# A change to a kernel

A Trainium2 kernel in Tile. Each change is traced through the code before it is run; then its result is given, and at the end why.

## The inputs

From the reference program:

~~~python
D_MODEL = 2048
BATCH = 1
SEQ = 256
DEPTH = 1
EPS = 1e-6
NEG = -1e30
Q_BLOCK = 128
MLA_HEADS = 8
MLA_Q_LORA = 512
MLA_KV_LORA = 256
MLA_NOPE = 128
MLA_ROPE = 64
MLA_V = 128
ROPE_THETA = 10000.0
NSA_HEADS = 16
NSA_GROUPS = 2
NSA_HPG = NSA_HEADS // NSA_GROUPS
NSA_DK = 64
CMP_LEN = 32
CMP_STRIDE = 16
CMP_HIDDEN = 128
SLC_LEN = 64
SLC_TOPK = 16
WINDOW = 512
FORCE_SCORE = 1e4
MIX_WIDTH = MLA_HEADS * MLA_V + NSA_HEADS * NSA_DK
IN_SIZES = (MLA_Q_LORA, MLA_KV_LORA, MLA_ROPE, NSA_HEADS * NSA_DK) + (NSA_GROUPS * NSA_DK,) * 6 + (3 * NSA_HEADS,)
IN_COLS = sum(IN_SIZES)
D_FF = -(-8 * D_MODEL // (3 * 256)) * 256
kernel_name = 'hybrid_mla_nsa_parallel_heads'
_drawn_inputs = setup_inputs
def setup_inputs(seed: int = 0) -> dict:
    key = jax.random.key(seed)
    ks = jax.random.split(key, 24)
    f32 = jnp.float32
    def nrm(k, shape, fan_in):
        return jax.random.normal(k, shape, f32) * (fan_in ** -0.5)
    def gain(k, shape):
        return 1.0 + 0.01 * jax.random.normal(k, shape, f32)
    L = DEPTH
    return {
        'x': jax.random.normal(ks[0], (BATCH, SEQ, D_MODEL), f32),
        'attn_norm_g': gain(ks[1], (L, D_MODEL)),
        'w_in': nrm(ks[2], (L, D_MODEL, IN_COLS), D_MODEL),
        'mla_q_norm_g': gain(ks[3], (L, MLA_Q_LORA)),
        'mla_kv_norm_g': gain(ks[4], (L, MLA_KV_LORA)),
        'w_uq': nrm(ks[5], (L, MLA_Q_LORA, MLA_HEADS * (MLA_NOPE + MLA_ROPE)), MLA_Q_LORA),
        'w_uk': nrm(ks[6], (L, MLA_KV_LORA, MLA_HEADS * MLA_NOPE), MLA_KV_LORA),
        'w_uv': nrm(ks[7], (L, MLA_KV_LORA, MLA_HEADS * MLA_V), MLA_KV_LORA),
        'cmp_pos_k': 0.1 * jax.random.normal(ks[8], (L, CMP_LEN, NSA_DK), f32),
        'cmp_pos_v': 0.1 * jax.random.normal(ks[9], (L, CMP_LEN, NSA_DK), f32),
        'w_cmp_k1': nrm(ks[10], (L, CMP_LEN * NSA_DK, CMP_HIDDEN), CMP_LEN * NSA_DK),
        'w_cmp_k2': nrm(ks[11], (L, CMP_HIDDEN, NSA_DK), CMP_HIDDEN),
        'w_cmp_v1': nrm(ks[12], (L, CMP_LEN * NSA_DK, CMP_HIDDEN), CMP_LEN * NSA_DK),
        'w_cmp_v2': nrm(ks[13], (L, CMP_HIDDEN, NSA_DK), CMP_HIDDEN),
        'w_o': nrm(ks[14], (L, MIX_WIDTH, D_MODEL), MIX_WIDTH),
        'ffn_norm_g': gain(ks[15], (L, D_MODEL)),
        'w_gate': nrm(ks[16], (L, D_MODEL, D_FF), D_MODEL),
        'w_up': nrm(ks[17], (L, D_MODEL, D_FF), D_MODEL),
        'w_down': nrm(ks[18], (L, D_FF, D_MODEL), D_FF),
        'final_norm_g': gain(ks[19], (D_MODEL,)),
    }
def setup_inputs(seed=0):
    import zlib
    import numpy as np
    out = dict(_drawn_inputs(seed))
    spreads = {}
    factors = {'attn_norm_g': 8.0,
     'mla_q_norm_g': 8.0,
     'mla_kv_norm_g': 8.0,
     'cmp_pos_k': 8.0,
     'ffn_norm_g': 30.265,
     'final_norm_g': 33.868,
     'cmp_pos_v': 8.0}
    for name, (base, spread) in spreads.items():
        noise = np.random.default_rng([zlib.crc32(name.encode()), seed]).standard_normal(out[name].shape)
        drawn = base * np.exp(spread * noise) if base else spread * noise
        out[name] = jnp.asarray(drawn.astype(out[name].dtype))
    for name, factor in factors.items():
        out[name] = (out[name] * factor).astype(out[name].dtype)
    return out
~~~

## The kernel

This version passes the check below.

~~~python
from contextlib import ExitStack
import numpy as np
import concourse.bass as bass
import concourse.tile as tile
from concourse import mybir
from concourse._compat import with_exitstack
F32 = mybir.dt.float32
F32R = mybir.dt.float32r
BF16 = mybir.dt.bfloat16
AF = mybir.ActivationFunctionType
ALU = mybir.AluOpType
AX = mybir.AxisListType
P = 128
S = 256
D = 2048
KD = D // P
FF = 5632
NF = FF // P
NFH = NF // 2
EPS = 1e-6
NEG = -1e30
C_Q, C_KV, C_KR, C_NQ = 0, 512, 768, 832
C_KC, C_VC, C_KS, C_VS, C_KW, C_VW, C_G = 1856, 1984, 2112, 2240, 2368, 2496, 2624
G1W = 880
KSW = 544
MLA_SCALE = 192.0 ** -0.5
NSA_SCALE = 0.125
def program():
    s = [("w", ("g1", k)) for k in range(KD)]
    def w(*keys):
        return [("w", k) for k in keys]
    def A(name, i):
        return [(name, i, 0), (name, i, 1)]
    s += [("rb0",)] + w(("q", 0, 0)) + [("gates",)] + w(("q", 0, 1), ("w1k", 0), ("q", 1, 0))
    s += [("rope_k",)] + w(("w1k", 1), ("q", 1, 1), ("w1v", 0), ("cq", 0, 0))
    s += [("ck",)] + w(("w1v", 1), ("cq", 0, 1))
    extra = [A("cq", 1), A("cq", 2), A("cq", 3), A("ckv", 0), A("ckv", 1), [("uk", 0)],
             [("uk", 1), ("uv", 0), ("uv", 1)], [("uq", 0), ("uq", 1), ("uq", 2)],
             [("woN", 0, 0), ("uq", 3), ("woN", 0, 1)]]
    after = {(0, 3): [("cv",)], (3, 0): [("ssq", "q")], (3, 2): [("rb", "q")],
             (5, 0): [("ssq", "kv")], (5, 1): [("rb", "kv")], (8, 0): [("rope", 0), ("rope", 1)]}
    for p in range(9):
        d = (A("q", p + 2) if p + 2 < 8 else []) + extra[p]
        if p < 8:
            s += [("qk", p, 0)]
        if p > 1:
            s += [("pvc", p - 2)]
        for i, k in enumerate(d):
            s += w(k) + after.get((p, i), [])
            if i == 0 and p > 0:
                s += [("t", p - 1, 0)]
            if i == 1:
                if p < 8:
                    s += [("qk", p, 1)]
                if p > 0:
                    s += [("pv", p - 1, 0), ("t", p - 1, 1), ("tc", p - 1)]
            if i == 2 and p > 0:
                s += [("pv", p - 1, 1)]
    s += [("mqk", 0), ("pvc", 7)]
    extra = [[("woN", 0, 2), ("woN", 0, 3)]]
    for dg in range(1, 4):
        extra += [([("uq", 3 + dg)] if dg < 3 else []) + [("woN", dg, 0), ("woN", dg, 1)],
                  [("woN", dg, 2), ("woN", dg, 3)]]
    for m in range(1, 8):
        d = extra[m - 1]
        s += [("mqk", m)] + w(d[0]) + [("mt", m - 1)] + w(*d[1:]) + [("mpv", m - 1)]
    s += [("mt", 7)] + w(("woM", 0, 0)) + [("mpv", 7)] + w(("woM", 0, 1), ("woM", 0, 2), ("woM", 0, 3))
    for dg in range(1, 4):
        s += w(("woM", dg, 0), ("woM", dg, 1)) + [("tp", dg - 1)] + w(("woM", dg, 2), ("woM", dg, 3))
    for h in range(2):
        for f in range(h * NFH, (h + 1) * NFH):
            if f == 0:
                s += w(("gate", 0, 0), ("up", 0, 0)) + [("tp", 3)] + w(("gate", 1, 0), ("up", 1, 0))
                s += [("rb2",)] + w(("gate", 0, 1), ("up", 0, 1), ("gate", 1, 1), ("up", 1, 1))
            elif f > 1:
                s += w(*A("gate", f), *A("up", f))
        s += [("w", ("down", h, dg, j)) for dg in range(4) for j in range(NFH // 2)]
    return s
def plan():
    return [k[1] for k in program() if k[0] == "w"]
def width(key):
    return G1W if key[0] == "g1" else 1024
class Stream:
    DMA_AHEAD = 3
    SPLIT_AHEAD = 2
    def __init__(self, nc, pool, order, src):
        self.nc, self.pool, self.order, self.src = nc, pool, order, src
        self.raw, self.done = {}, {}
        self.nd = self.ns = self.nu = 0
        self.cuts = {0: (0, 368, G1W)}
        self.apart = {}
    def _dma(self, upto):
        while self.nd < min(upto, len(self.order)):
            i = self.nd
            w = width(self.order[i])
            t = self.pool.tile([P, 1024], F32, tag="wraw", name=f"wraw{i}", bufs=self.DMA_AHEAD)
            cut = self.cuts.get(i, (0, w))
            for c0, c1 in zip(cut, cut[1:]):
                self.nc.sync.dma_start(t[:, c0:c1], self.src(i)[:, c0:c1])
            self.raw[i] = t
            self.nd += 1
    def _split(self, upto):
        nc = self.nc
        while self.ns < min(upto, len(self.order)):
            i = self.ns
            self._dma(i + 1)
            raw = self.raw.pop(i)
            if self.order[i][0] in ("w1k", "w1v"):
                self.done[i] = raw
            else:
                w = width(self.order[i])
                if i in self.apart:
                    hi, lo = (self.apart[i].tile([P, 1024], F32R, name=f"w{n}{i}") for n in ("hi", "lo"))
                else:
                    hi, lo = (self.pool.tile([P, 1024], F32R, tag=f"w{n}", name=f"w{n}{i}", bufs=3)
                              for n in ("hi", "lo"))
                cut = self.cuts.get(i, (0, w))
                for c0, c1 in zip(cut, cut[1:]):
                    nc.scalar.copy(hi[:, c0:c1], raw[:, c0:c1])
                    nc.vector.tensor_sub(lo[:, c0:c1], raw[:, c0:c1], hi[:, c0:c1].bitcast(F32))
                self.done[i] = (hi, lo)
            self.ns += 1
    def get(self, key):
        i = self.nu
        assert self.order[i] == key, (self.order[i], key)
        self.nu += 1
        self._dma(i + self.DMA_AHEAD)
        self._split(i + self.SPLIT_AHEAD)
        return self.done.pop(i)
@with_exitstack
def layer_kernel(ctx: ExitStack, tc: tile.TileContext, a: dict, out: bass.AP):
    nc = tc.nc
    order = plan()
    i_w = [i for i, k in enumerate(order) if k[0] != "g1"][0]
    def wsrc(i):
        return a["g1"][i] if i < i_w else a["w"][i - i_w]
    cp = ctx.enter_context(tc.tile_pool(name="consts", bufs=1))
    wp = ctx.enter_context(tc.tile_pool(name="weights", bufs=1))
    W = Stream(nc, wp, order, wsrc)
    gcols = cp.tile([P, 38], F32, name="gcols")
    identb = cp.tile([P, P], BF16, name="identb")
    maskb = cp.tile([P, 2, P], BF16, name="maskb")
    cst1 = cp.tile([P, 544], F32, name="cst1")
    ident, maskf, w2 = cst1[:, 0:128], cst1[:, 128:256], cst1[:, 256:384]
    VM = cst1[:, 384:448].rearrange("p (t h c) -> p t h c", t=2, h=2)
    VV = cst1[:, 448:512].rearrange("p (t h c) -> p t h c", t=2, h=2)
    posk, posv = cst1[:, 512:528], cst1[:, 528:544]
    cst2 = cp.tile([P, 640], F32, name="cst2")
    perm, cosT, sinT = cst2[:, 0:128], cst2[:, 128:384], cst2[:, 384:640]
    dummy = cp.tile([P, 2], F32, name="dummy")
    half = cp.tile([P, 2], F32, name="half")
    ones = cp.tile([P, 1], F32, name="ones")
    x = cp.tile([P, 2, D], F32, name="x")
    RB = cp.tile([P, S], F32, name="RB")
    RBq = cp.tile([P, S], F32, name="RBq")
    RBkv = cp.tile([P, S], F32, name="RBkv")
    rstd = cp.tile([P, 4, 2], F32, name="rstd")
    ssq = cp.tile([P, 2, 2, 4], F32, name="ssq")
    gates = cp.tile([P, 2, 48], F32, name="gates")
    oT = cp.tile([P, 16, 2, S], F32R, name="oT")
    nc.gpsimd.memset(half, -0.5)
    nc.gpsimd.memset(ones, 1.0)
    nc.sync.dma_start(gcols, a["gcols"])
    nc.scalar.activation(dummy, half, AF.Exp)
    def rms_rstd(dst, ss, n):
        nc.vector.tensor_scalar(dst, ss, 1.0 / n, EPS, op0=ALU.mult, op1=ALU.add)
        nc.gpsimd.tensor_tensor(dst, dst, half, op=ALU.pow)
    def bcast_rows(dst, col, ps):
        for t in range(2):
            nc.tensor.transpose(ps[:, t * P:(t + 1) * P], col[:, t:t + 1].to_broadcast([P, P]), ident)
        nc.scalar.copy(dst, ps[:, 0:S])
    def mmA(ps, hi, lo, act, start, stop):
        nc.tensor.matmul(ps[0:hi.shape[1], :], hi, act, start=start, stop=False)
        nc.tensor.matmul(ps[0:hi.shape[1], 0:S], lo, act[:, 0, :], start=False, stop=stop)
    def mm3(ps, hi, lo, act, start, stop):
        nc.tensor.matmul(ps, hi, act[:, 0, :], start=start, stop=False)
        nc.tensor.matmul(ps, hi, act[:, 1, :], start=False, stop=False)
        nc.tensor.matmul(ps, lo, act[:, 0, :], start=False, stop=stop)
    ps = ctx.enter_context(tc.tile_pool(name="ps", bufs=1, space=bass.MemoryType.PSUM))
    def bank(tag, name):
        return ps.tile([P, 512], F32, tag=tag, name=name, bufs=2 if tag in ("ds", "PT") else 1)
    def bank2(name):
        return ps.tile([P, 2, 512], F32, tag="S1", name=name)
    ctx.enter_context(tc.manual_schedule(engines={mybir.EngineType.PE}))
    steps = iter(program())
    att = ctx.enter_context(ExitStack())
    hp = ctx.enter_context(tc.tile_pool(name="hT", bufs=1))
    ap = att.enter_context(tc.tile_pool(name="att", bufs=1))
    def square_sum(t, i):
        sq = ap.tile([P, 512], F32, tag="scr", name="sq", bufs=3)
        nc.scalar.activation(sq, x[:, t, i * 512:(i + 1) * 512], AF.Square, accum_out=ssq[:, 0, t, i:i + 1])
    def evac(pt, rb, name, rows=P, tag="u"):
        u = ap.tile([P, S], F32, tag=tag, name=f"u_{name}", bufs=2 if tag == "u" else 1)
        nc.vector.tensor_mul(u[:rows], pt[:rows, 0:S], rb[:rows])
        return u
    def evac2(pt, rb, name):
        u = ap.tile([P, 2, S], F32, tag="scr", name=f"u_{name}", bufs=3)
        nc.vector.tensor_mul(u, pt.rearrange("p (a c) -> p a c", a=2), rb[:, None, :].to_broadcast([P, 2, S]))
        return u
    hT = hp.tile([P, KD, 2, S], F32R, tag="big", name="hT")
    KS = [ap.tile([P, KSW], F32R, name=f"KS{g}") for g in range(2)]
    KA = [ap.tile([P, KSW], F32R, name=f"KA{g}") for g in range(2)]
    ps_k = [bank("ds", "ps_kc"), bank("ds", "ps_vc"), bank("S0", "ps_krg")]
    s1 = bank2("ps_kskw")
    ps_k += [s1[:, 0, :], s1[:, 1, :]]
    ps_v = [bank("PT", "ps_v0"), bank("PT", "ps_v1")]
    cols = [(0, 128), (128, 256), (256, 368), (368, 496), (496, 624)]
    def after(dst):
        nc.gpsimd.tensor_copy(dst, lo[:, 0:1].bitcast(F32))
    xcs = {}
    for k in range(KD):
        if k in (0, 1, 6, 10):
            c0 = (k + 3) // 4 * 4 if k < 6 else k + 2
            t = xcs[c0] = ap.tile([P, 4, S], F32, tag="xt", name=f"xt{c0}", bufs=2)
            if k == 0:
                nc.sync.dma_start(t[:, 0:1, :], a["xT"][:, 0:1, :])
                W._dma(1)
                nc.sync.dma_start(t[:, 1:4, :], a["xT"][:, 1:4, :])
            else:
                after(t[:, 0, 0:1])
                nc.sync.dma_start(t, a["xT"][:, c0:c0 + 4, :])
        xc = xcs[k - k % 4]
        if k == 3:
            after(cst1[:, 0:1])
            nc.sync.dma_start(cst1, a["c1"])
        if k in (5, 7, 9, 11):
            i = (k - 5) // 2
            t, xs = i // 2, slice(i % 2 * 1024, i % 2 * 1024 + 1024)
            after(x[:, t, xs.start:xs.start + 1])
            nc.sync.dma_start(x[:, t, xs], a["x"][:, t, xs])
        if k == 13:
            after(cst2[:, 0:1])
            nc.sync.dma_start(cst2, a["c2"])
        if k == 14:
            nc.vector.tensor_copy(identb, ident)
            nc.vector.tensor_copy(maskb, maskf[:, None, :].to_broadcast([P, 2, P]))
            for g in range(2):
                nc.gpsimd.dma_start(KA[g][64:70, :], a["augk"])
            for t in range(2):
                for i in range(4):
                    square_sum(t, i)
            nc.vector.tensor_reduce(ssq[:, 1, :, 0], ssq[:, 0, :, :], axis=AX.X, op=ALU.add)
            rms_rstd(rstd[:, 0, :], ssq[:, 1, :, 0], D)
        nc.scalar.activation(hT[:, k, 0, :], xc[:, k % 4, :], AF.Copy, scale=gcols[:, k:k + 1])
        nc.vector.scalar_tensor_tensor(hT[:, k, 1, :], xc[:, k % 4, :], gcols[:, k:k + 1],
                                       hT[:, k, 0, :].bitcast(F32), op0=ALU.mult, op1=ALU.subtract)
        assert next(steps) == ("w", ("g1", k))
        hi, lo = W.get(("g1", k))
        st, sp = k == 0, k == KD - 1
        for pt, (c0, c1) in zip(ps_k, cols):
            mm3(pt[0:c1 - c0, 0:S], hi[:, c0:c1], lo[:, c0:c1], hT[:, k], st, sp)
        for t in range(2):
            h_, l_ = hT[:, k, 0, t * P:(t + 1) * P], hT[:, k, 1, t * P:(t + 1) * P]
            nc.tensor.matmul(ps_v[t][:, 0:S], h_, hi[:, 624:880], start=st, stop=False)
            nc.tensor.matmul(ps_v[t][:, 0:S], h_, lo[:, 624:880], start=False, stop=False)
            nc.tensor.matmul(ps_v[t][:, 0:S], l_, hi[:, 624:880], start=False, stop=sp)
    assert next(steps) == ("rb0",)
    bcast_rows(RB, rstd[:, 0, :], bank("O", "ps_rb"))
    kc = evac(ps_k[0], RB, "kc")
    vc = evac(ps_k[1], RB, "vc")
    krg = evac(ps_k[2], RB, "krg", rows=112, tag="krg")
    def blocks_of(src, pos, name):
        t = ap.tile([P, 768], F32, tag="e", name=f"bl_{name}", bufs=4)
        bl = t[:, 0:512].rearrange("p (j g c) -> p j g c", j=16, g=2)
        k2 = t[:, 512:768].rearrange("p (g m) -> p g m", g=2)
        nc.gpsimd.memset(t[:, 0:512], 0.0)
        for g in range(2):
            for l in range(2):
                nc.scalar.copy(k2[64 * l:64 * l + 64, g, :], src[64 * g:64 * g + 64, l:S:2])
        for g in range(2):
            for j in (0, 8):
                nc.gpsimd.tensor_tensor(bl[:, j:j + 8, g, 0:15],
                                        k2[:, g, j:j + 120].rearrange("p (c l) -> p l c", l=8),
                                        pos[:, j:j + 8, None].to_broadcast([P, 8, 15]), op=ALU.add)
        return bl
    def put_keys(u, off, name):
        khi = ap.tile([P, S], F32R, tag="kh", name=f"kh_{name}")
        nc.scalar.copy(khi, u)
        kv = [t.rearrange("p (a c) -> p a c", a=2)[:, :, off:off + P] for t in KS]
        ka = [t.rearrange("p (a c) -> p a c", a=2)[:, :, off:off + P] for t in KA]
        for g in range(2):
            r = slice(64 * g, 64 * g + 64)
            hv = khi[r].bitcast(F32).rearrange("p (a c) -> p a c", a=2)
            uv = u[r].rearrange("p (a c) -> p a c", a=2)
            nc.vector.tensor_copy(kv[g][0:64], hv)
            nc.scalar.copy(kv[g][64:128], hv)
            nc.vector.tensor_sub(ka[g][0:64], uv, hv)
    bl = {"k": blocks_of(kc, posk, "k"), "v": blocks_of(vc, posv, "v")}
    put_keys(evac(ps_k[3], RB, "ks"), 0, "ks")
    put_keys(evac(ps_k[4], RB, "kw"), P, "kw")
    VH = ap.tile([P, 2, 4, 2, 64], F32R, name="VH")
    VL = ap.tile([P, 2, 4, 2, 64], F32R, name="VL")
    for t in range(2):
        vf = ap.tile([P, S], F32, tag="u", name=f"vf{t}", bufs=2)
        nc.vector.tensor_scalar(vf, ps_v[t][:, 0:S], rstd[:, 0, t:t + 1], None, op0=ALU.mult)
        vf4 = vf.rearrange("p (b c) -> p b c", b=4)
        nc.scalar.copy(VH[:, t, :, 0, :], vf4)
        nc.scalar.copy(VH[:, t, :, 1, :], VH[:, t, :, 0, :].bitcast(F32))
        nc.vector.tensor_sub(VL[:, t, :, 0, :], vf4, VH[:, t, :, 0, :].bitcast(F32))
        nc.vector.tensor_copy(VL[:, t, :, 1, :], VL[:, t, :, 0, :].bitcast(F32))
    def do_gates():
        gp = bank("S0", "ps_g")
        for t in range(2):
            nc.tensor.transpose(gp[:, t * P:t * P + 112], krg[0:112, t * P:(t + 1) * P], ident[0:112, 0:112])
        nc.scalar.activation(gates, gp[:, 0:S].rearrange("p (t c) -> p t c", t=2)[:, :, 64:112], AF.Exp, scale=-1.0)
        nc.vector.tensor_scalar(gates, gates, 1.0, None, op0=ALU.add)
        nc.vector.reciprocal(gates, gates)
    VCS = [ap.tile([80, 2, 64], F32R, name=f"VCS{g}") for g in range(2)]
    PCT = [ap.tile([80, 512], F32R, name=f"PCT{i}") for i in range(2)]
    for t in VCS + PCT:
        nc.gpsimd.memset(t.bitcast(F32), 0.0)
    st = {}
    def compress_hidden(which, j, w):
        if j == 0:
            st["h" + which] = bank("PT", f"ps_h{which}")
        for jj in range(8):
            nc.tensor.matmul(st["h" + which][:, 0:32], w[:, jj * P:(jj + 1) * P], bl[which][:, 8 * j + jj, :, :],
                             start=j == 0 and jj == 0, stop=j == 1 and jj == 7)
        if j == 1:
            e = ap.tile([P, 32], F32, tag="he", name=f"he{which}")
            hs = ap.tile([P, 32], F32, tag="hs" + which, name=f"hs{which}")
            hid = st["h" + which][:, 0:32]
            nc.scalar.activation(e, hid, AF.Exp, scale=-1.0)
            nc.vector.tensor_scalar(e, e, 1.0, None, op0=ALU.add)
            nc.vector.reciprocal(e, e)
            nc.vector.tensor_mul(hs, hid, e)
            st["hs" + which] = hs
    def compress_keys():
        o = st["hk"][:, 256:512]
        nc.tensor.matmul(o[0:64, 0:32], w2[:, 0:64], st["hsk"], start=True, stop=True)
        for g in range(2):
            src = o[0:64, 16 * g:16 * g + 16]
            nc.scalar.copy(KS[g][0:64, 256:272], src)
            nc.scalar.copy(KS[g][64:128, 256:272], src)
            nc.vector.tensor_sub(KA[g][0:64, 256:272], src, KS[g][0:64, 256:272].bitcast(F32))
    def compress_values():
        o = st["hv"][:, 256:512]
        for g in range(2):
            nc.tensor.matmul(o[0:16, 64 * g:64 * g + 64], st["hsv"][:, 16 * g:16 * g + 16], w2[:, 64:128],
                             start=True, stop=True)
            src = o[0:16, 64 * g:64 * g + 64]
            for r in (0, 64):
                for d in range(2):
                    nc.scalar.copy(VCS[g][r:r + 16, d, :], src)
            for d in range(2):
                nc.vector.tensor_sub(VCS[g][32:48, d, :], src, VCS[g][0:16, d, :].bitcast(F32))
    def nsa_q(p, pt):
        qs = ap.tile([P, 2, S], F32R, tag="qs", name=f"qs{p}", bufs=2)
        qa = ap.tile([P, 2, S], F32R, tag="qa", name=f"qa{p}", bufs=2)
        nc.gpsimd.dma_start(qa[64:70], a["augq"][:, 2 * p:2 * p + 2, :])
        u = evac(pt, RB, f"q{p}")
        nc.scalar.copy(qs[0:64, 0, :], u[0:64])
        nc.scalar.copy(qs[64:128, 1, :], u[64:128])
        nc.vector.tensor_sub(qs[64:128, 0, :], u[0:64], qs[0:64, 0, :].bitcast(F32))
        nc.vector.tensor_sub(qs[0:64, 1, :], u[64:128], qs[64:128, 1, :].bitcast(F32))
        nc.gpsimd.tensor_copy(qa[0:64, 0, :], qs[0:64, 0, :].bitcast(F32))
        nc.scalar.copy(qa[0:64, 1, :], qs[64:128, 1, :].bitcast(F32))
        st["q", p] = qs, qa
    def nsa_scores(p, hh):
        g, h = p // 4, 2 * p + hh
        qs, qa = st["q", p]
        if hh == 0:
            st["sc", p] = ap.tile([P, 2, 2, 16], F32, tag="sc", name=f"sc{p}", bufs=2)
        sc = st["sc", p]
        s0 = bank("S0", f"s0_{h}")
        s1 = bank2(f"s1_{h}")
        q0, q1 = slice(0, P), slice(P, S)
        nc.tensor.matmul(s0[:, 0:272], qs[:, hh, q0], KS[g][:, 0:272], start=True, stop=False)
        nc.tensor.matmul(s0[:, 0:272], qa[0:70, hh, q0], KA[g][0:70, 0:272], start=False, stop=False)
        nc.tensor.matmul(s0[:, 0:256], identb, maskb, start=False, stop=True)
        nc.tensor.matmul(s1[:, 0, 0:272], qs[:, hh, q1], KS[g][:, 0:272], start=True, stop=False)
        nc.tensor.matmul(s1[:, 0, 0:272], qa[0:70, hh, q1], KA[g][0:70, 0:272], start=False, stop=True)
        nc.tensor.matmul(s1[:, 1, 0:256], qs[:, hh, q1], KS[g][:, 272:528], start=True, stop=False)
        nc.tensor.matmul(s1[:, 1, 0:256], qa[0:70, hh, q1], KA[g][0:70, 272:528], start=False, stop=False)
        nc.tensor.matmul(s1[:, 1, 0:256], identb, maskb, start=False, stop=True)
        nm = ap.tile([P, 2, 2], F32, tag="nm", name=f"nm{h}", bufs=2)
        ls = ap.tile([P, 2, 2], F32, tag="ls", name=f"ls{h}", bufs=2)
        v0 = s0[:, 0:256].rearrange("p (r k) -> p r k", r=2)
        v1 = s1[:, :, 0:256].rearrange("p b (r k) -> p r b k", r=2)
        nc.vector.tensor_reduce(nm[:, 0, :], v0, axis=AX.X, op=ALU.max)
        nc.vector.tensor_reduce(nm[:, 1, :], v1, axis=AX.XY, op=ALU.max)
        nc.vector.tensor_scalar(nm, nm, -NSA_SCALE, None, op0=ALU.mult)
        nc.vector.tensor_add(sc[:, 0, hh, :], s0[:, 256:272], VM[:, 0, 0, :])
        nc.vector.tensor_add(sc[:, 1, hh, :], s1[:, 0, 256:272], VM[:, 1, 0, :])
        e = ap.tile([P, 768], F32, tag="e", name=f"e{h}", bufs=4)
        for r in range(2):
            nc.scalar.activation(e[:, r * P:(r + 1) * P], v0[:, r, :], AF.Exp, bias=nm[:, 0, r:r + 1],
                                 scale=NSA_SCALE, accum_out=ls[:, 0, r:r + 1])
        for r in range(2):
            ev = e[:, S + r * S:S + (r + 1) * S].rearrange("p (b k) -> p b k", b=2)
            nc.scalar.activation(ev, v1[:, r, :, :], AF.Exp, bias=nm[:, 1, r:r + 1],
                                 scale=NSA_SCALE, accum_out=ls[:, 1, r:r + 1])
        nc.vector.reciprocal(ls, ls)
        nc.vector.tensor_mul(ls, ls, gates[:, :, 3 * h + 1:3 * h + 3])
        for r in range(2):
            w = e[:, r * P:(r + 1) * P]
            nc.vector.tensor_scalar(w, w, ls[:, 0, r:r + 1], None, op0=ALU.mult)
            w = e[:, S + r * S:S + (r + 1) * S]
            nc.vector.tensor_scalar(w, w, ls[:, 1, r:r + 1], None, op0=ALU.mult)
        st["e", p, hh] = e
        if hh == 1:
            mc = ap.tile([P, 2, 2], F32, tag="mc", name=f"mc{p}", bufs=2)
            lc = ap.tile([P, 2, 2], F32, tag="lc", name=f"lc{p}", bufs=2)
            nc.vector.tensor_reduce(mc, sc, axis=AX.X, op=ALU.max)
            nc.gpsimd.tensor_tensor(sc, sc, mc[:, :, :, None].to_broadcast([P, 2, 2, 16]), op=ALU.subtract)
            nc.scalar.activation(sc, sc, AF.Exp, scale=NSA_SCALE)
            nc.vector.tensor_reduce(lc, sc, axis=AX.X, op=ALU.add)
            nc.vector.reciprocal(lc, lc)
            nc.vector.tensor_mul(lc, lc, gates[:, :, 6 * p:6 * p + 6:3])
            nc.gpsimd.tensor_tensor(sc, sc, VV, op=ALU.mult)
            nc.gpsimd.tensor_tensor(sc, sc, lc[:, :, :, None].to_broadcast([P, 2, 2, 16]), op=ALU.mult)
    def nsa_transpose(p, r):
        ph = ap.tile([P, 2, 384], F32R, tag="ph", name=f"ph{p}_{r}", bufs=2)
        pl = ap.tile([P, 2, 384], F32R, tag="pl", name=f"pl{p}_{r}", bufs=2)
        for hh in range(2):
            pt = bank("PT", f"pt{p}_{r}_{hh}")
            e = st["e", p, hh]
            for i, c in enumerate((r * P, S + r * S, S + r * S + P)):
                nc.tensor.transpose(pt[:, i * P:(i + 1) * P], e[:, c:c + P], ident)
            nc.scalar.copy(ph[:, hh, :], pt[:, 0:384])
            nc.vector.tensor_sub(pl[:, hh, :], pt[:, 0:384], ph[:, hh, :].bitcast(F32))
        st["pt", p, r] = ph, pl
    def nsa_pv(p, r):
        g = p // 4
        if r == 0:
            st["o"] = ps.tile([P, 2, S], F32, tag="O", name=f"o{p}")
        o = st["o"]
        ph, pl = st["pt", p, r]
        for c in range(2):
            vh = VH[:, c, 2 * r + g].rearrange("p a d -> p (a d)")
            vl = VL[:, c, 2 * r + g].rearrange("p a d -> p (a d)")
            cs = slice(0, S) if c == 0 else slice(S, 384)
            oo = o if c == 0 else o[:, :, P:S]
            nc.tensor.matmul(oo, vh, ph[:, :, cs], start=r == 0 and c == 0, stop=False)
            nc.tensor.matmul(oo, vl, ph[:, :, cs], start=False, stop=False)
            nc.tensor.matmul(oo, vh, pl[:, :, cs], start=False, stop=False)
    def cmp_transpose(p):
        sc = st["sc", p]
        pc = bank("ds" if p < 7 else "S0", f"pc{p}")
        for hh in range(2):
            for t in range(2):
                nc.tensor.transpose(pc[0:16, hh * S + t * P:hh * S + (t + 1) * P], sc[:, t, hh, :], ident)
        q = PCT[p % 2]
        nc.scalar.copy(q[0:16, :], pc[0:16, :])
        nc.vector.tensor_copy(q[32:48, :], q[0:16, :].bitcast(F32))
        nc.vector.tensor_sub(q[64:80, :], pc[0:16, :], q[0:16, :].bitcast(F32))
    def cmp_pv(p):
        g, o = p // 4, st["o"]
        nc.tensor.matmul(o, VCS[g].rearrange("p a d -> p (a d)"), PCT[p % 2].rearrange("p (a c) -> p a c", a=2),
                         start=False, stop=True)
        for hh in range(2):
            rr = slice(64 * hh, 64 * hh + 64)
            nc.scalar.copy(oT[rr, 8 + p, 0, :], o[rr, hh, :])
            nc.vector.tensor_sub(oT[rr, 8 + p, 1, :], o[rr, hh, :], oT[rr, 8 + p, 0, :].bitcast(F32))
    cqT = ap.tile([P, 4, 2, S], F32R, name="cqT")
    ckvT = ap.tile([P, 2, 2, S], F32R, tag="xt", name="ckvT", bufs=2)
    sqs = ap.tile([P, 2, S], F32, tag="xt", name="sqs", bufs=2)
    KRH = ap.tile([P, S], F32R, name="KRH")
    KRL = ap.tile([P, S], F32R, name="KRL")
    QR = oT[:, 4:8]
    def split(dh, dl, u, eng=nc.vector):
        nc.scalar.copy(dh, u)
        eng.tensor_sub(dl, u, dh.bitcast(F32))
    def latent(pt, dst, i, gi, name):
        u = evac(pt, RB, name)
        g = gcols[:, gi:gi + 1]
        if i == 0:
            nc.scalar.activation(sqs[:, 0, :], u, AF.Square)
        else:
            nc.scalar.activation(sqs[:, 1, :], u, AF.Square)
            nc.vector.tensor_add(sqs[:, 0, :], sqs[:, 0, :], sqs[:, 1, :])
        nc.scalar.activation(dst[:, i, 0, :], u, AF.Copy, scale=g)
        nc.vector.scalar_tensor_tensor(dst[:, i, 1, :], u, g, dst[:, i, 0, :].bitcast(F32),
                                       op0=ALU.mult, op1=ALU.subtract)
    def latent_sum(name):
        which, n = (1, 512) if name == "q" else (2, 256)
        sp = bank("ds", f"ps_ss{name}")
        for t in range(2):
            nc.tensor.matmul(sp[:, t:t + 1], sqs[:, 0, t * P:(t + 1) * P], ones, start=True, stop=True)
        rms_rstd(rstd[:, which, :], sp[:, 0:2], n)
    def latent_rows(name):
        which, rb = (1, RBq) if name == "q" else (2, RBkv)
        bcast_rows(rb, rstd[:, which, :], bank("ds", f"ps_rb{name}"))
    def rope_key():
        rp = bank("S0", "ps_ropek")
        nc.tensor.matmul(rp[0:64, 0:S], perm[0:64, 0:64], krg[0:64], start=True, stop=True)
        t = ap.tile([P, S], F32, tag="u", name="rt_k", bufs=2)
        nc.vector.tensor_mul(t[0:64], rp[0:64, 0:S], sinT[0:64])
        nc.gpsimd.tensor_mul(krg[0:64], krg[0:64], cosT[0:64])
        nc.gpsimd.tensor_add(t[0:64], krg[0:64], t[0:64])
        split(KRH[0:64], KRL[0:64], t[0:64])
        nc.scalar.copy(KRH[64:128], KRH[0:64].bitcast(F32))
        nc.vector.tensor_copy(KRL[64:128], KRL[0:64].bitcast(F32))
    def rope_queries(j):
        u = st["qr", j]
        if j == 0:
            st["rope"] = bank2("ps_ropeq")
        rp = st["rope"][:, j, :]
        nc.tensor.matmul(rp, perm, u.rearrange("p a c -> p (a c)"), start=True, stop=True)
        rp = rp.rearrange("p (a c) -> p a c", a=2)
        b = [P, 2, S]
        nc.vector.tensor_mul(rp, rp, sinT[:, None, :].to_broadcast(b))
        nc.gpsimd.tensor_mul(u, u, cosT[:, None, :].to_broadcast(b))
        nc.vector.tensor_add(u, rp, u)
        q = QR[:, 2 * j:2 * j + 2]
        nc.scalar.copy(q[0:64, :, 0, :], u[0:64])
        nc.scalar.copy(q[64:128, :, 1, :], u[64:128])
        nc.vector.tensor_sub(q[64:128, :, 0, :], u[0:64], q[0:64, :, 0, :].bitcast(F32))
        nc.vector.tensor_sub(q[0:64, :, 1, :], u[64:128], q[64:128, :, 1, :].bitcast(F32))
    def mla_scores(m):
        hh, qn, qr = m % 2, st["qn", m], QR[:, m // 2]
        sb = bank("S0", f"ms_{m}")
        hr = slice(64 * hh, 64 * hh + 64)
        for t, sv in ((0, sb[:, 0:P]), (1, sb[:, P:384])):
            q_ = slice(t * P, (t + 1) * P)
            n = (t + 1) * P
            nc.tensor.matmul(sv, qn[:, 0, q_], KN[:, m, 0, 0:n], start=True, stop=False)
            nc.tensor.matmul(sv, qn[:, 0, q_], KN[:, m, 1, 0:n], start=False, stop=False)
            nc.tensor.matmul(sv, qn[:, 1, q_], KN[:, m, 0, 0:n], start=False, stop=False)
            nc.tensor.matmul(sv, qr[:, hh, q_], KRH[:, 0:n], start=False, stop=False)
            nc.tensor.matmul(sv, qr[hr, hh, q_], KRL[hr, 0:n], start=False, stop=False)
            nc.tensor.matmul(sv[:, n - P:n], identb, maskb[:, 0, :], start=False, stop=True)
        nm = ap.tile([P, 2, 2], F32, tag="nm", name=f"mnm{m}", bufs=2)
        ls = ap.tile([P, 2, 2], F32, tag="ls", name=f"mls{m}", bufs=2)
        nc.vector.tensor_reduce(nm[:, 0, 0:1], sb[:, 0:P], axis=AX.X, op=ALU.max)
        nc.vector.tensor_reduce(nm[:, 0, 1:2], sb[:, P:384], axis=AX.X, op=ALU.max)
        nc.vector.tensor_scalar(nm[:, 0, :], nm[:, 0, :], -MLA_SCALE, None, op0=ALU.mult)
        e = ap.tile([P, 768], F32, tag="e", name=f"me{m}", bufs=4)
        for t, c in ((0, slice(0, P)), (1, slice(P, 384))):
            nc.scalar.activation(e[:, c], sb[:, c], AF.Exp, bias=nm[:, 0, t:t + 1], scale=MLA_SCALE,
                                 accum_out=ls[:, 0, t:t + 1])
        nc.vector.reciprocal(ls[:, 0, :], ls[:, 0, :])
        for t, c in ((0, slice(0, P)), (1, slice(P, 384))):
            nc.vector.tensor_scalar(e[:, c], e[:, c], ls[:, 0, t:t + 1], None, op0=ALU.mult)
        st["me", m] = e
    def mla_transpose(m):
        e = st["me", m]
        pt = bank("PT", f"mpt{m}")
        for i in range(3):
            nc.tensor.transpose(pt[:, i * P:(i + 1) * P], e[:, i * P:(i + 1) * P], ident)
        ph = ap.tile([P, 2, 384], F32R, tag="ph", name=f"mph{m}", bufs=2)
        pl = ap.tile([P, 2, 384], F32R, tag="pl", name=f"mpl{m}", bufs=2)
        split(ph[:, 0, :], pl[:, 0, :], pt[:, 0:384])
        st["mp", m] = ph, pl
    def mla_pv(m):
        ph, pl = st["mp", m]
        o = ps.tile([P, 2, S], F32, tag="O", name=f"mo{m}")
        mc = slice(m * P, (m + 1) * P)
        for c in range(2):
            cs = slice(0, S) if c == 0 else slice(S, 384)
            oo = o[:, 0, :] if c == 0 else o[:, 0, P:S]
            nc.tensor.matmul(oo, VMM[:, c, 0, mc], ph[:, 0, cs], start=c == 0, stop=False)
            nc.tensor.matmul(oo, VMM[:, c, 1, mc], ph[:, 0, cs], start=False, stop=False)
            nc.tensor.matmul(oo, VMM[:, c, 0, mc], pl[:, 0, cs], start=False, stop=c == 1)
        split(oT[:, m, 0, :], oT[:, m, 1, :], o[:, 0, :])
    def transpose_x(dg):
        for k2 in range(2):
            tp = bank("S0" if k2 == 0 else "O", f"tp{dg}_{k2}")
            for kk in range(2):
                k = 4 * dg + 2 * k2 + kk
                for t in range(2):
                    nc.tensor.transpose(tp[:, kk * S + t * P:kk * S + (t + 1) * P], x[:, t, k * P:(k + 1) * P], ident)
            for kk in range(2):
                k = 4 * dg + 2 * k2 + kk
                g = gcols[:, 16 + k:17 + k]
                src = tp[:, kk * S:(kk + 1) * S]
                nc.scalar.activation(h2T[:, k, 0, :], src, AF.Copy, scale=g)
                nc.vector.scalar_tensor_tensor(h2T[:, k, 1, :], src, g, h2T[:, k, 0, :].bitcast(F32),
                                               op0=ALU.mult, op1=ALU.subtract)
    def w_in_block(key, w):
        name, i, j = key
        hi, lo = w
        if j == 0:
            st["in"] = bank("O" if (name, i) == ("q", 0) else "ds", f"ps_{name}{i}")
        for kk in range(8):
            k, c = 8 * j + kk, slice(kk * P, (kk + 1) * P)
            mm3(st["in"][:, 0:S], hi[:, c], lo[:, c], hT[:, k], k == 0, k == KD - 1)
        if j == 1:
            if name == "q":
                nsa_q(i, st["in"])
            elif name == "cq":
                latent(st["in"], cqT, i, 32 + i, f"cq{i}")
            else:
                latent(st["in"], ckvT, i, 36 + i, f"ckv{i}")
    def w_uk(j, w):
        hi, lo = w
        for i in range(2):
            m = 4 * j + 2 * i
            pt = bank("ds", f"ps_kn{m}")
            for b in range(2):
                for k in range(2):
                    c = slice((4 * i + 2 * b + k) * P, (4 * i + 2 * b + k + 1) * P)
                    mm3(pt[:, b * S:(b + 1) * S], hi[:, c], lo[:, c], ckvT[:, k], k == 0, k == 1)
            u = evac2(pt, RBkv, f"kn{m}")
            split(KN[:, m:m + 2, 0, :], KN[:, m:m + 2, 1, :], u, nc.gpsimd)
    def w_uv(j, w):
        hi, lo = w
        for t in range(2):
            pt = bank("ds", f"ps_mv{j}{t}")
            for k in range(2):
                h_, l_ = ckvT[:, k, 0, t * P:(t + 1) * P], ckvT[:, k, 1, t * P:(t + 1) * P]
                wh, wl = hi[:, k * 512:(k + 1) * 512], lo[:, k * 512:(k + 1) * 512]
                nc.tensor.matmul(pt, h_, wh, start=k == 0, stop=False)
                nc.tensor.matmul(pt, h_, wl, start=False, stop=False)
                nc.tensor.matmul(pt, l_, wh, start=False, stop=k == 1)
            vf = ap.tile([P, 512], F32, tag="scr", name=f"mvf{j}{t}", bufs=3)
            cs = slice(j * 512, (j + 1) * 512)
            nc.scalar.activation(vf, pt, AF.Copy, scale=rstd[:, 2, t:t + 1])
            split(VMM[:, t, 0, cs], VMM[:, t, 1, cs], vf, nc.gpsimd)
    def w_uq(j, w):
        hi, lo = w
        pt = bank("ds" if j < 3 else "PT", f"ps_uq{j}")
        for b in range(2):
            for k in range(4):
                c = slice((4 * b + k) * P, (4 * b + k + 1) * P)
                mm3(pt[:, b * S:(b + 1) * S], hi[:, c], lo[:, c], cqT[:, k], k == 0, k == 3)
        u = evac2(pt, RBq, f"uq{j}")
        if j < 2:
            st["qr", j] = u
        else:
            for b in range(2):
                m = 2 * (j - 2) + b
                qn = ap.tile([P, 2, S], F32R, tag="qa" if b else "qs", name=f"qn{m}", bufs=2)
                split(qn[:, 0, :], qn[:, 1, :], u[:, b, :])
                st["qn", m] = qn
    def w_o(key, w):
        name, dg, j = key
        hi, lo = w
        c0 = 2 * j + (8 if name == "woN" else 0)
        if j == 0:
            if dg % 2 == 0:
                st["wo"] = [bank("ds", f"{name}{dg}_{t}") for t in range(2)]
            else:
                b = bank2(f"{name}{dg}")
                st["wo"] = [b[:, 0, :], b[:, 1, :]]
        pts = st["wo"]
        for k in range(2):
            wh, wl = hi[:, k * 512:(k + 1) * 512], lo[:, k * 512:(k + 1) * 512]
            for t in range(2):
                h_, l_ = oT[:, c0 + k, 0, t * P:(t + 1) * P], oT[:, c0 + k, 1, t * P:(t + 1) * P]
                first, last = j == 0 and k == 0, j == 3 and k == 1
                nc.tensor.matmul(pts[t], h_, wh, start=first, stop=False)
                nc.tensor.matmul(pts[t], h_, wl, start=False, stop=False)
                nc.tensor.matmul(pts[t], l_, wh, start=False, stop=last)
        if j == 3:
            for t in range(2):
                xs = x[:, t, dg * 512:(dg + 1) * 512]
                nc.vector.tensor_add(xs, xs, pts[t])
            if name == "woM":
                for t in range(2):
                    square_sum(t, dg)
    KN = VMM = h2T = None
    for step in steps:
        op, args = step[0], step[1:]
        if op == "w":
            key = args[0]
            n = key[0]
            if n == "gate":
                break
            if n == "uk" and KN is None:
                big = hp.tile([P, KD, 2, S], F32R, tag="big", name="kn_v")
                KN = big[:, 0:8]
                VMM = big[:, 8:16].rearrange("p (t s a) h c -> p t s (a h c)", t=2, s=2)
            if n == "woM" and h2T is None:
                h2T = hp.tile([P, KD, 2, S], F32R, tag="big", name="h2T")
            w = W.get(key)
            if n in ("q", "cq", "ckv"):
                w_in_block(key, w)
            elif n in ("w1k", "w1v"):
                compress_hidden(n[2], key[1], w)
            elif n in ("woN", "woM"):
                w_o(key, w)
            else:
                {"uk": w_uk, "uv": w_uv, "uq": w_uq}[n](key[1], w)
        else:
            {"gates": do_gates, "rope_k": rope_key, "ck": compress_keys, "cv": compress_values,
             "ssq": latent_sum, "rb": latent_rows, "rope": rope_queries, "qk": nsa_scores, "t": nsa_transpose,
             "pv": nsa_pv, "tc": cmp_transpose, "pvc": cmp_pv, "mqk": mla_scores, "mt": mla_transpose,
             "mpv": mla_pv, "tp": transpose_x}[op](*args)
    def gate_up(key, w):
        n, f, j = key
        hi, lo = w
        if j == 0:
            st[n, f] = bank("ds" if n == "gate" else "PT", f"{n}{f}")
        for kk in range(8):
            k, c = 8 * j + kk, slice(kk * P, (kk + 1) * P)
            mmA(st[n, f], hi[:, c], lo[:, c], h2T[:, k], k == 0, k == KD - 1)
    while step[0] == "w":
        gate_up(step[1], W.get(step[1]))
        step = next(steps)
    transpose_x(*step[1:])
    nc.vector.tensor_reduce(ssq[:, 1, :, 0], ssq[:, 0, :, :], axis=AX.X, op=ALU.add)
    rms_rstd(rstd[:, 3, :], ssq[:, 1, :, 0], D)
    att.close()
    fp = ctx.enter_context(tc.tile_pool(name="ffn", bufs=1))
    aT = fp.tile([P, NFH, 2, S], F32R, name="aT")
    gfin = fp.tile([P, D], F32, name="gfin")
    nc.gpsimd.dma_start(gfin, a["gfin"])
    W.apart = {len(order) - 2: fp, len(order) - 1: fp}
    def next_weights(*key):
        assert next(steps) == ("w", key)
        return W.get(key)
    def activate(h, f):
        t2 = fp.tile([P, 2, S], F32, tag="t2", name=f"t2_{h}_{f}", bufs=2)
        u = fp.tile([P, 2, S], F32, tag="gu", name=f"u_{h}_{f}", bufs=2)
        sl = fp.tile([P, S], F32, tag="sl", name=f"sl_{h}_{f}", bufs=2)
        for b, n in enumerate(("gate", "up")):
            pt = st[n, h * NFH + f]
            nc.scalar.copy(t2[:, b, :], pt[:, S:])
            nc.vector.tensor_add(t2[:, b, :], pt[:, 0:S], t2[:, b, :])
        nc.gpsimd.tensor_mul(u, t2, RB[:, None, :].to_broadcast([P, 2, S]))
        nc.scalar.activation(sl, u[:, 0, :], AF.Silu)
        nc.vector.tensor_mul(u[:, 1, :], sl, u[:, 1, :])
        split(aT[:, f, 0, :], aT[:, f, 1, :], u[:, 1, :])
    for h in range(2):
        done = 0
        while done < NFH:
            step = next(steps)
            if step[0] == "rb2":
                bcast_rows(RB, rstd[:, 3, :], bank2("ps_rb2")[:, 0, :])
                continue
            n, f, j = step[1]
            gate_up(step[1], W.get(step[1]))
            if (n, j) == ("up", 1):
                activate(h, f - h * NFH)
                done += 1
        for dg in range(4):
            if dg % 2 == 0:
                dn = bank2(f"dn{h}_{dg}")
                pts = [dn[:, 0, :], dn[:, 1, :]]
            else:
                pts = [bank("S0", f"dn{h}_{dg}_0"), bank("O", f"dn{h}_{dg}_1")]
            last = h == 1 and dg == 3
            ntile = NFH // 2
            def down(t, j, w):
                hi, lo = w
                for k in range(2):
                    f = 2 * j + k
                    wh, wl = hi[:, k * 512:(k + 1) * 512], lo[:, k * 512:(k + 1) * 512]
                    h_, l_ = aT[:, f, 0, t * P:(t + 1) * P], aT[:, f, 1, t * P:(t + 1) * P]
                    nc.tensor.matmul(pts[t], h_, wh, start=f == 0, stop=False)
                    nc.tensor.matmul(pts[t], h_, wl, start=False, stop=False)
                    nc.tensor.matmul(pts[t], l_, wh, start=False, stop=f == NFH - 1)
            held = []
            for j in range(ntile):
                w = next_weights("down", h, dg, j)
                down(0, j, w)
                if last and j >= ntile - 4:
                    held.append((j, w))
                else:
                    down(1, j, w)
            for t in range(2):
                if t == 1:
                    for j, w in held:
                        down(1, j, w)
                xs = x[:, t, dg * 512:(dg + 1) * 512]
                nc.vector.tensor_add(xs, xs, pts[t])
                if h == 0:
                    continue
                sq = fp.tile([P, 512], F32, tag="sq", name=f"fsq{dg}{t}", bufs=2)
                nc.scalar.activation(sq, xs, AF.Square, accum_out=ssq[:, 0, t, dg:dg + 1])
                if not last:
                    nc.gpsimd.tensor_mul(xs, xs, gfin[:, dg * 512:(dg + 1) * 512])
                    continue
                r = rstd[:, 0, t:t + 1]
                nc.vector.tensor_reduce(ssq[:, 1, t, 1:2], ssq[:, 0, t, :], axis=AX.X, op=ALU.add)
                nc.vector.tensor_scalar(r, ssq[:, 1, t, 1:2], 1.0 / D, EPS, op0=ALU.mult, op1=ALU.add)
                nc.gpsimd.tensor_tensor(r, r, half[:, 0:1], op=ALU.pow)
                for c0, c1 in ((0, 512), (512, 1024), (1024, 1536), (1536, 2048)):
                    xv = x[:, t, c0:c1]
                    if c0 == 1536:
                        nc.vector.scalar_tensor_tensor(xv, xv, r, gfin[:, c0:c1], op0=ALU.mult, op1=ALU.mult)
                    elif c0 == 512:
                        nc.scalar.activation(xv, xv, AF.Copy, scale=r)
                    else:
                        nc.vector.tensor_scalar(xv, xv, r, None, op0=ALU.mult)
                    nc.sync.dma_start(out[0, t * P:(t + 1) * P, c0:c1], xv)
def _chunks(w, k0, k1, c0, c1):
    return w[k0 * P:k1 * P, c0:c1].reshape(k1 - k0, P, c1 - c0).transpose(1, 0, 2).reshape(P, -1)
def _pack(inp):
    w_in, w_o = inp["w_in"][0], inp["w_o"][0]
    g1 = np.concatenate([w_in[:, C_KC:C_KC + 128], w_in[:, C_VC:C_VC + 128], w_in[:, C_KR:C_KR + 64],
                         w_in[:, C_G:C_G + 48], w_in[:, C_KS:C_KS + 128], w_in[:, C_KW:C_KW + 128],
                         w_in[:, C_VS:C_VS + 128], w_in[:, C_VW:C_VW + 128]], axis=1).reshape(KD, P, G1W)
    uq = inp["w_uq"][0].reshape(512, 8, 192)
    uqs = [uq[:, 2 * j:2 * j + 2, 128:].reshape(512, 128) for j in range(4)] + [uq[:, m, :128] for m in range(8)]
    uk, uv = inp["w_uk"][0], inp["w_uv"][0]
    w1 = {n: inp["w_cmp_" + n + "1"][0].reshape(16, P, P).transpose(1, 0, 2).reshape(P, 2048) for n in "kv"}
    order = [k for k in plan() if k[0] != "g1"]
    w = np.empty((len(order), P, 1024), np.float32)
    base = {"q": C_NQ, "cq": C_Q, "ckv": C_KV}
    for i, k in enumerate(order):
        n = k[0]
        if n in base:
            c = base[n] + k[1] * P
            w[i] = _chunks(w_in, 8 * k[2], 8 * k[2] + 8, c, c + P)
        elif n in ("w1k", "w1v"):
            w[i] = w1[n[2]][:, k[1] * 1024:(k[1] + 1) * 1024]
        elif n == "uk":
            w[i] = np.concatenate([_chunks(uk, 0, 2, m * P, (m + 1) * P) for m in range(4 * k[1], 4 * k[1] + 4)], 1)
        elif n == "uv":
            w[i] = _chunks(uv, 0, 2, 512 * k[1], 512 * k[1] + 512)
        elif n == "uq":
            w[i] = np.concatenate([_chunks(uqs[b], 0, 4, 0, P) for b in (2 * k[1], 2 * k[1] + 1)], 1)
        elif n == "woN":
            w[i] = _chunks(w_o, 8 + 2 * k[2], 10 + 2 * k[2], 512 * k[1], 512 * k[1] + 512)
        elif n == "woM":
            w[i] = _chunks(w_o, 2 * k[2], 2 * k[2] + 2, 512 * k[1], 512 * k[1] + 512)
        elif n in ("gate", "up"):
            w[i] = _chunks(inp["w_" + n][0], 8 * k[2], 8 * k[2] + 8, k[1] * P, (k[1] + 1) * P)
        elif n == "down":
            r = k[1] * NFH + 2 * k[3]
            w[i] = _chunks(inp["w_down"][0], r, r + 2, 512 * k[2], 512 * k[2] + 512)
        else:
            raise ValueError(k)
    return g1, w
def _round12(v):
    m, e = np.frexp(v.astype(np.float64))
    return np.ldexp(np.rint(m * 4096.0) / 4096.0, e)
def _constants():
    t = np.arange(S)
    c = {"ident": np.eye(P, dtype=np.float32)}
    pm = np.zeros((P, P), np.float32)
    for m in range(P):
        pm[(m // 64) * 64 + (m + 32) % 64, m] = 1.0
    c["perm"] = pm
    qi, ki = np.meshgrid(np.arange(P), np.arange(P), indexing="ij")
    c["maskf"] = np.where(ki <= qi, 0.0, NEG).astype(np.float32)
    inv = np.float32(10000.0) ** (-np.arange(0, 64, 2, dtype=np.float32) / np.float32(64))
    ang = t.astype(np.float32)[:, None] * inv[None, :]
    co, si = np.cos(ang).T.astype(np.float32), np.sin(ang).T.astype(np.float32)
    c["cosT"] = np.concatenate([co] * 4, 0)
    c["sinT"] = np.concatenate([-si, si] * 2, 0)
    ce = 16 * np.arange(16) + 31
    valid = (ce[None, :] <= t[:, None]) & (np.arange(16) < 15)[None, :]
    vm = np.where(valid, 0.0, NEG)
    vm[:, 15] = -3e38
    def tok(v):
        v = v.astype(np.float32).reshape(2, P, 1, 16).transpose(1, 0, 2, 3)
        return np.ascontiguousarray(np.broadcast_to(v, (P, 2, 2, 16)))
    c["VM"], c["VV"] = tok(vm), tok(valid)
    pos = np.zeros(KSW)
    pos[0:128] = pos[128:256] = np.arange(128)
    pos[256:272] = ce
    pos[272:400] = pos[400:528] = np.arange(128, 256)
    one = np.ones(KSW)
    c["augk"] = np.stack([pos, one, one, pos, one, one]).astype(np.float32)
    slope = (np.float32(2.0) ** (np.float32(-8.0) * np.arange(1, 17, dtype=np.float32) / np.float32(16)))
    slope = 8.0 * slope.astype(np.float64)
    sh = _round12(slope)
    sl = slope - sh
    rows = []
    for s_ in (sh, sl):
        st = -s_[:, None] * t[None, :]
        sth = _round12(st)
        rows += [np.broadcast_to(s_[:, None], (16, S)), sth, st - sth]
    c["augq"] = np.stack(rows).astype(np.float32)
    return c
def kernel(**inputs):
    import concourse.bacc as _bacc
    import concourse.tile as _tile
    from concourse.bass_utils import run_bass_kernel_spmd as _run
    inp = {k: np.asarray(v) for k, v in inputs.items()}
    arr = _constants()
    arr["g1"], arr["w"] = _pack(inp)
    x0 = inp["x"][0]
    arr["xT"] = x0.T.reshape(KD, P, S).transpose(1, 0, 2)
    arr["x"] = x0.reshape(2, P, D).transpose(1, 0, 2)
    arr["gcols"] = np.concatenate([inp[n][0].reshape(-1, P).T for n in
                                   ("attn_norm_g", "ffn_norm_g", "mla_q_norm_g", "mla_kv_norm_g")], 1)
    for n in "kv":
        arr["pos" + n] = inp["cmp_pos_" + n][0].reshape(16, P).T
    arr["w2"] = np.concatenate([inp["w_cmp_k2"][0], inp["w_cmp_v2"][0]], 1)
    arr["gfin"] = np.broadcast_to(inp["final_norm_g"][None, :], (P, D))
    pv = [np.ascontiguousarray(arr.pop(n)).reshape(P, -1) for n in
          ("ident", "maskf", "w2", "VM", "VV", "posk", "posv", "perm", "cosT", "sinT")]
    arr["c1"], arr["c2"] = np.concatenate(pv[:7], 1), np.concatenate(pv[7:], 1)
    arr = {k: np.ascontiguousarray(v) for k, v in arr.items()}
    nc = _bacc.Bacc("TRN2", target_bir_lowering=False, num_devices=1)
    aps = {k: nc.dram_tensor(f"in_{k}_dram", v.shape, mybir.dt.from_np(v.dtype), kind="ExternalInput").ap()
           for k, v in arr.items()}
    out = nc.dram_tensor("out_0_dram", (1, S, D), mybir.dt.from_np(np.dtype("float32")), kind="ExternalOutput").ap()
    with _tile.TileContext(nc, schedule_with_timeline_sim=True) as tc:
        layer_kernel(tc, aps, out)
    r = _run(nc, [{f"in_{k}_dram": v for k, v in arr.items()}], core_ids=[0])
    return r.results[0]["out_0_dram"]
~~~

## The check

Each version is built for the chip and then run in the instruction-level simulator with its race detector on. The run must end, and the outputs must be finite and agree with the reference within bounds. A version can fail by a data race, a semaphore race, a deadlock, NaN or inf, wrong values, a read of memory that it has not written, or a refusal by the build. The simulator fills memory that was never written with NaN and refuses most reads of bytes that still belong to an earlier tile. Tile gives a tile its slot at its first write; tiles of one tag take their slots in the order in which the code first writes them, while other ready work may be reordered; a deadlock over slots is found when the kernel is built. The race detector takes semaphore waits and drains, with what follows from them, as order. Queue order serves between TensorE's matmuls and transposes, except in the row-tile case below; on another engine it does not order a compute instruction's write after an earlier compute instruction's read, whatever the distance. It also counts as data races, when nothing orders them, two engines on one PSUM bank and 32-partition quadrant, reads included; two matmuls from different row tiles of one tiling mode into one bank and quadrant; and two Pool instructions in which different Q7 cores both read or both write the same 16 partitions, the cores being counted from each operand's start partition. A wait on an engine's compute instruction covers its earlier compute instructions. Most reads of SBUF or PSUM bytes last written under another tensor's name are refused, padding included.

## Change 1, to the kernel above

~~~diff
--- before.py
+++ after.py
@@ -37,33 +37,39 @@
     extra = [A("cq", 1), A("cq", 2), A("cq", 3), A("ckv", 0), A("ckv", 1), [("uk", 0)],
              [("uk", 1), ("uv", 0), ("uv", 1)], [("uq", 0), ("uq", 1), ("uq", 2)],
              [("woN", 0, 0), ("uq", 3), ("woN", 0, 1)]]
-    after = {(0, 3): [("cv",)], (3, 0): [("ssq", "q")], (3, 2): [("rb", "q")],
-             (5, 0): [("ssq", "kv")], (5, 1): [("rb", "kv")], (8, 0): [("rope", 0), ("rope", 1)]}
+    after = {(0, 3): [("cv",)], (3, 0): [("ssq", "q")], (3, 3): [("rb", "q")],
+             (5, 0): [("ssq", "kv")], (5, 2): [("rb", "kv")], (8, 0): [("rope", 0)], (8, 1): [("rope", 1)]}
+    late = []
     for p in range(9):
         d = (A("q", p + 2) if p + 2 < 8 else []) + extra[p]
         if p < 8:
             s += [("qk", p, 0)]
-        if p > 1:
-            s += [("pvc", p - 2)]
+        s += late
+        late = []
         for i, k in enumerate(d):
-            s += w(k) + after.get((p, i), [])
+            s += w(k)
             if i == 0 and p > 0:
-                s += [("t", p - 1, 0)]
+                s += [("t", p - 1, 0), ("tc", p - 1)]
             if i == 1:
                 if p < 8:
                     s += [("qk", p, 1)]
                 if p > 0:
-                    s += [("pv", p - 1, 0), ("t", p - 1, 1), ("tc", p - 1)]
+                    s += [("t", p - 1, 1)]
             if i == 2 and p > 0:
-                s += [("pv", p - 1, 1)]
-    s += [("mqk", 0), ("pvc", 7)]
+                s += [("pv", p - 1, 0)]
+                late = [("pv", p - 1, 1), ("pvc", p - 1)]
+            if i == 3:
+                s += late[:1]
+                late = late[1:]
+            s += after.get((p, i), [])
+    s += [("mqk", 0)] + late
     extra = [[("woN", 0, 2), ("woN", 0, 3)]]
     for dg in range(1, 4):
         extra += [([("uq", 3 + dg)] if dg < 3 else []) + [("woN", dg, 0), ("woN", dg, 1)],
                   [("woN", dg, 2), ("woN", dg, 3)]]
     for m in range(1, 8):
         d = extra[m - 1]
-        s += [("mqk", m)] + w(d[0]) + [("mt", m - 1)] + w(*d[1:]) + [("mpv", m - 1)]
+        s += w(d[0]) + [("mqk", m), ("mt", m - 1)] + w(*d[1:]) + [("mpv", m - 1)]
     s += [("mt", 7)] + w(("woM", 0, 0)) + [("mpv", 7)] + w(("woM", 0, 1), ("woM", 0, 2), ("woM", 0, 3))
     for dg in range(1, 4):
         s += w(("woM", dg, 0), ("woM", dg, 1)) + [("tp", dg - 1)] + w(("woM", dg, 2), ("woM", dg, 3))
@@ -338,6 +344,7 @@
         for g in range(2):
             nc.tensor.matmul(o[0:16, 64 * g:64 * g + 64], st["hsv"][:, 16 * g:16 * g + 16], w2[:, 64:128],
                              start=True, stop=True)
+        for g in range(2):
             src = o[0:16, 64 * g:64 * g + 64]
             for r in (0, 64):
                 for d in range(2):
@@ -436,7 +443,7 @@
             nc.tensor.matmul(oo, vh, pl[:, :, cs], start=False, stop=False)
     def cmp_transpose(p):
         sc = st["sc", p]
-        pc = bank("ds" if p < 7 else "S0", f"pc{p}")
+        pc = bank("O", f"pc{p}")
         for hh in range(2):
             for t in range(2):
                 nc.tensor.transpose(pc[0:16, hh * S + t * P:hh * S + (t + 1) * P], sc[:, t, hh, :], ident)
@@ -609,7 +616,7 @@
             split(VMM[:, t, 0, cs], VMM[:, t, 1, cs], vf, nc.gpsimd)
     def w_uq(j, w):
         hi, lo = w
-        pt = bank("ds" if j < 3 else "PT", f"ps_uq{j}")
+        pt = bank("ds" if j < 3 else "S0" if j == 3 else "PT", f"ps_uq{j}")
         for b in range(2):
             for k in range(4):
                 c = slice((4 * b + k) * P, (4 * b + k + 1) * P)
~~~

### Trace

1. The hunks.
- 1a. `after`: `("rb","q")` moves from (3,2) to (3,3), `("rb","kv")` from (5,1) to (5,2), `("rope",1)` to (8,1). These steps now come at the end of each trip of `i`. Tags ds, S1, scr.
- 1b. `tc` moves to i == 0, `pv(p-1,0)` to i == 2, `pv(p-1,1)` and `pvc` into `late`. Tags O, PT, ph, pl, e, sc, and PCT.
- 1c. MLA loop: `w(d[0])` now precedes `mqk m`. Tags S0, PT, qs, qa.
- 1d. `compress_values`: both matmuls come before the copies. Bank `st["hv"]`.
- 1e. `pc` moves to tag O, one slot.
- 1f. `ps_uq3` moves to tag S0, one slot.

2. PSUM total. ds 2, PT 2, S0 1, O 1, S1 2 make 8 banks, with no new tag. TensorE runs under `manual_schedule`, so a tile that takes a slot before the holder's later TensorE use would close a cycle. Steps 3 to 9 test this per tag.

3. The new order, by hand.
- p=0, d has 4 items: qk00, q20, q21, qk01, cq10, cq11, cv.
- p=1: qk10, q30, t00, tc0, q31, qk11, t01, cq20, pv00, cq21, pv01. `late` is left as [pvc0].
- p=2: qk20, pvc0, q40, t10, tc1, q41, qk21, t11, cq30, pv10, cq31, pv11. p=3 and p=4 have the same shape, with ssq q after tc2 and rb q after pv21.
- p=5, d = q70, q71, uk0: qk50, pvc3, q70, t40, tc4, ssq kv, q71, qk51, t41, uk0, pv40, rb kv. `late` holds both steps.
- p=6: qk60, pv41, pvc4, uk1, t50, tc5, uv0, qk61, t51, uv1, pv50.
- p=8: pv61, pvc6, woN00, t70, tc7, rope0, uq3, t71, rope1, woN01, pv70, then mqk0, pv71, pvc7.
Every d has at least 3 items, so i == 2 is reached on every trip and no `pv` or `pvc` is lost.

4. Tag O. Does `pc{p}` take the slot while `o{p-1}` is open? The order is o0 (pv00 to pvc0, at the start of p=2), pc1, o1, pvc1, pc2. On the short trips pv41 and pvc4 open p=6 ahead of tc5, and pvc6 precedes tc7. Before pc0 the slot held `ps_q0`, drained by `nsa_q(0)`. `mo0` follows pvc7. `st["o"]` is replaced at pv(p,0) only after pvc(p-1) has read it. The holders never overlap.

5. `tc(p-1)` reads `sc{p-1}`, finished in qk(p-1,1) on the previous trip. With 2 slots, sc{p+1} is written after tc(p-1). `PCT[p % 2]` is rewritten by tc(p+2), long after pvc(p). VCS is written by cv at p=0, ahead of pvc0. No early read here.

6. Tags ph/pl (2 slots) and e (4). ph50 reuses the slot of ph40, read at pv40 in p=5. ph51 reuses ph41, read by pv41 at the start of p=6. mph0 follows pv70. e(p,1) needs the slot of e(p-2,1), freed by t(p-2,1) a trip earlier. me0 follows t61. All releases come earlier in TensorE order.

7. Tags ds and PT. In p=3: ps_q5 opens at q50, ps_ssq takes the other slot, ps_ckv0 follows, and ps_rbq takes the second slot after ckv01. At p=8 `woN0` holds both ds banks from woN00 to woN03. The steps between use PT, O, S1 and S0 only. ps_hv on PT is released by cv before t00. Neither tag runs short.

8. Tags S0, S1, scr at p=8. ps_uq3 follows s0_15 and is drained by `evac2` before ms_0. `ps_ropeq` lives from rope0 to rope1, and the next S1 tile is woN1. On scr (3 slots) u_uq0, u_uq1, u_uq2 fill it at p=7. u_uq3 needs a free slot: rope0 precedes uq3 and frees u_uq0, and u_uq2 is freed by its splits. qn2 on qs reuses the slot of qn0, read by mqk0, which comes after uq3, t71, rope1, woN01 and pv70. Is that a cycle? The split `nc.scalar.copy(dh, u)` into qn2 waits for mqk0. In the passing order uq3 also preceded mqk0, with pv70, t71, tc7 between; ScalarE is outside the manual schedule and Tile places other ready work first. ms_0 needs only the `evac2` read of ps_uq3, whose scr slot is free. No cycle shows.

9. Hunk 1c. `("uq",4)` is d[0] at m=2, now before mqk2; qn4 waits on mqk2 and qn5 on mqk3, as qn5 did before. ps_uq4 is drained by `evac2` into a free scr slot. mqk4 and mqk6 still follow uq4 (m=2) and uq5 (m=4). woN(dg) reads oT chunks 8 to 15; woN03 reads chunk 15 after pvc7. woN01 reads chunks 10 and 11, written at pvc2 and pvc3. QR is written by rope0 before mqk0. These close.

10. Hunk 1d. Both matmuls use `start=True` in one bank. The Trainium skill, PSUM — Partial Sum Buffer, states that a first matmul clears the written-bits of the bank's quadrant, not the data. Columns 0:64 of `o` keep g=0's result, and nothing accumulates afterwards. Tile orders the ScalarE and VectorE reads of the bank. The values are unchanged.

11. `("rb","q")` at (3,3). RBq is read by `evac2(pt, RBq, f"uq{j}")`, first at p=7. The write in p=3 is well ahead. `sqs`: ssq q runs before latent ckv0 rewrites it, and ssq kv follows ckv11 in p=4.

12. `("rb","kv")` at (5,2). At p=5, `A("q", 7)` gives items 0 and 1, and `extra[5] = [("uk", 0)]` is item 2. The loop emits `s += w(k)` first and `s += after.get((p, i), [])` last. So the order is uk0, pv40, rb kv. `w_uk` runs `u = evac2(pt, RBkv, f"kn{m}")`, which executes `nc.vector.tensor_mul(u, pt..., rb[:, None, :].to_broadcast([P, 2, S]))` for m = 0 and 2. The only writer of RBkv is `nc.scalar.copy(dst, ps[:, 0:S])` in `bcast_rows`, called from `latent_rows("kv")`. In the old order (5,1) placed it just before uk0; now it is traced after. `RBkv = cp.tile([P, S], F32, name="RBkv")` has no memset and no DMA.

13. What Tile makes of that. It draws dependencies from the traced order, so the two reads have no producer, and the later copy is ordered after them as a write after a read. That leaves no race. All 128 partitions by 256 columns of RBkv are read unwritten on every schedule. If the read were let through, NaN would enter KN heads 0 to 3, their scores, oT and the output. The tile gets its slot at first write, so the builder might also object to a read ahead of it; how it treats that is not in the printed lines, and the Trainium skill does not say.

14. Weighing. The slot suspicions in steps 4 to 9 close. The fault in steps 12 and 13 is certain: RBkv is read in `w_uk(0)` before it is written. That read of never-written memory is met before any NaN reaches an output. The version is forecast to fail there, with NaN as the second possibility and a build refusal third.

Verdict before the run: it reads memory that it has not written, or goes out of bounds (chance of passing: 3 in 100).

### Result

The version read memory that it had not written, or went out of bounds.

~~~text
RuntimeError: Attempt to read data for sbuf tensor RBkv_72 (id: 17) accessed memory that's uninitialized
~~~

## Trying a fix

Step 12 already found this fault. The message names RBkv_72 (id: 17), the tile whose only writer is `latent_rows("kv")`; at (5,2) that writer follows uk0, which reads it through `evac2`. A repair must place it after ssq kv and before uk0: key (5,1) does both.

~~~diff
--- before.py
+++ after.py
@@ -39,5 +39,5 @@
              [("woN", 0, 0), ("uq", 3), ("woN", 0, 1)]]
     after = {(0, 3): [("cv",)], (3, 0): [("ssq", "q")], (3, 3): [("rb", "q")],
-             (5, 0): [("ssq", "kv")], (5, 2): [("rb", "kv")], (8, 0): [("rope", 0)], (8, 1): [("rope", 1)]}
+             (5, 0): [("ssq", "kv")], (5, 1): [("rb", "kv")], (8, 0): [("rope", 0)], (8, 1): [("rope", 1)]}
     late = []
     for p in range(9):
~~~

The order in p=5 becomes ssq kv, q71, qk51, t41, rb kv, uk0, pv40, so RBkv is written in full before `w_uk` reads it. `ps_rbkv` needs a ds slot: ps_q7 is drained by `evac` and ps_sskv by `rms_rstd`. RBq is written in p=3, ahead of uq0 in p=7. The remaining risk is a second fault among the moved O and S0 tiles, whose holders do not overlap in the traced order. Chance of passing: 88 in 100.

The patched version passed the check.

The run confirms that the repaired schedule passes; the patched version was not run on a chip. The patch cures the fault, because `RBkv` now has its producer before `w_uk(0)`. It gives up only the move of that key to `(5, 2)`; the step still follows qk51 and t41, later than in the kernel before the change. `("rb", "q")` at `(3, 3)` needs no mending, and no hunk was tested alone.

## Why change 1 failed

The deciding rule comes from the code: `program()` fixes the traced order, so a reader emitted before the writer has no producer. Before the change the same `(5, 1)` key put the write right after q71, ahead of the reads.

A chip would be harmed too (not run): `KN` heads 0 to 3 would be scaled by stale SBUF bytes instead of the kv norm factor.

The trace in hindsight. Step 12 decided it. Steps 8 and 9 each hold a false claim about slots, and step 12's "just before uk0" is loose: in the old order qk51, pv40, t41 and tc4 stood between. The result settles step 13's doubt about the builder: the build accepted the order, and the simulator stopped at the read before NaN spread. Step 8 is wrong that qn2 reuses the slot of qn0 and waits for mqk0: `qs` has `bufs=2`, both its slots are free once qk71 in p=7 is done, and qn0 and qn2 take the slots of qs6 and qs7, so no reordering of ScalarE work is needed. Step 9 is wrong in the same way: qn4 needs the slot of qn0, freed by mqk0, and qn5 that of qn1, freed by mqk1, not mqk2 and mqk3. Neither error touches the verdict. The patched version differs from the failing one only in the `(5, 1)` key, and the build accepted both, so the slot suspicions of steps 4 to 9 close at the build.

To carry over. When a change moves a step's key in a schedule table such as `after`, list that trip's items by index and check that the step writing a tile is still emitted before the first step that reads it.
